# A change to a kernel

A Trainium2 kernel in Tile. Each change is traced through the code before it is run; then its result is given, and at the end why.

## The inputs

From the reference program:

~~~python
D_MODEL = 1024
BATCH = 1
SEQ = 1024
DEPTH = 1
HEAD_DIM = 64
MIX_WIDTH = D_MODEL
SB_WIDTH = MIX_WIDTH // 2
SB_HEADS = SB_WIDTH // HEAD_DIM
DF_V_DIM = 2 * HEAD_DIM
DF_WIDTH = MIX_WIDTH - SB_WIDTH
DF_HEADS = DF_WIDTH // DF_V_DIM
DF_QK_WIDTH = DF_HEADS * 2 * HEAD_DIM
IN_PROJ_WIDTH = 3 * SB_WIDTH + 2 * DF_QK_WIDTH + DF_WIDTH
SCALE = HEAD_DIM ** -0.5
Q_BLOCK = 128
ALIBI_SLOPES = tuple(2.0 ** (-8.0 * (h + 1) / DF_HEADS) for h in range(DF_HEADS))
N_GROUPS = 4
EXPERTS_PER_GROUP = 4
N_EXPERTS = N_GROUPS * EXPERTS_PER_GROUP
TOP_K_IN_GROUP = 2
D_EXPERT = D_MODEL // 2
PLE_DIM = 256
NORM_EPS = 1e-6
kernel_name = 'hymba_stickbreak_diffattn_hmoe_ple'
_drawn_inputs = setup_inputs
def setup_inputs(seed: int = 0) -> dict:
    key = jax.random.key(seed)
    ks = jax.random.split(key, 23)
    f32 = jnp.float32
    def nrm(k, shape, scale):
        return jax.random.normal(k, shape, f32) * scale
    def gain(k, shape):
        return 1.0 + 0.02 * jax.random.normal(k, shape, f32)
    return {
        'x': nrm(ks[0], (BATCH, SEQ, D_MODEL), 1.0),
        'p': nrm(ks[1], (DEPTH, BATCH, SEQ, PLE_DIM), 1.0),
        'g_mix': gain(ks[2], (DEPTH, D_MODEL)),
        'w_in': nrm(ks[3], (DEPTH, D_MODEL, IN_PROJ_WIDTH), D_MODEL ** -0.5),
        'lambda_q1': nrm(ks[4], (DEPTH, HEAD_DIM), 0.1),
        'lambda_k1': nrm(ks[5], (DEPTH, HEAD_DIM), 0.1),
        'lambda_q2': nrm(ks[6], (DEPTH, HEAD_DIM), 0.1),
        'lambda_k2': nrm(ks[7], (DEPTH, HEAD_DIM), 0.1),
        'g_sb_out': gain(ks[8], (DEPTH, SB_WIDTH)),
        'g_df_out': gain(ks[9], (DEPTH, DF_V_DIM)),
        'w_out': nrm(ks[10], (DEPTH, MIX_WIDTH, D_MODEL), MIX_WIDTH ** -0.5),
        'g_ffn': gain(ks[11], (DEPTH, D_MODEL)),
        'w_router_group': nrm(ks[12], (DEPTH, D_MODEL, N_GROUPS), D_MODEL ** -0.5),
        'b_router_group': nrm(ks[13], (DEPTH, N_GROUPS), 0.01),
        'w_router_expert': nrm(ks[14], (DEPTH, D_MODEL, N_EXPERTS), D_MODEL ** -0.5),
        'b_router_expert': nrm(ks[15], (DEPTH, N_EXPERTS), 0.01),
        'w_expert_gate': nrm(ks[16], (DEPTH, N_EXPERTS, D_MODEL, D_EXPERT), D_MODEL ** -0.5),
        'w_expert_up': nrm(ks[17], (DEPTH, N_EXPERTS, D_MODEL, D_EXPERT), D_MODEL ** -0.5),
        'w_expert_down': nrm(ks[18], (DEPTH, N_EXPERTS, D_EXPERT, D_MODEL), D_EXPERT ** -0.5),
        'g_ple': gain(ks[19], (DEPTH, D_MODEL)),
        'w_ple_gate': nrm(ks[20], (DEPTH, D_MODEL, D_MODEL), D_MODEL ** -0.5),
        'w_ple_proj': nrm(ks[21], (DEPTH, PLE_DIM, D_MODEL), PLE_DIM ** -0.5),
        'g_final': gain(ks[22], (D_MODEL,)),
    }
def setup_inputs(seed=0):
    import zlib
    import numpy as np
    out = dict(_drawn_inputs(seed))
    spreads = {}
    factors = {'lambda_q2': 3.162,
     'g_sb_out': 3.092,
     'g_df_out': 3.678,
     'g_ffn': 2.993,
     'b_router_group': 5.89,
     'b_router_expert': 8.0,
     'g_ple': 8.0,
     'g_final': 2.828}
    for name, (base, spread) in spreads.items():
        noise = np.random.default_rng([zlib.crc32(name.encode()), seed]).standard_normal(out[name].shape)
        drawn = base * np.exp(spread * noise) if base else spread * noise
        out[name] = __import__('jax').numpy.asarray(drawn.astype(out[name].dtype))
    for name, factor in factors.items():
        out[name] = (out[name] * factor).astype(out[name].dtype)
    return out
~~~

## The kernel

This version passes the check below. Parts that the changes do not touch are left out, as marked.

~~~python
import math
from contextlib import ExitStack
import concourse.bass as bass
import concourse.tile as tile
from concourse import mybir
FT = mybir.dt.float32
FR = mybir.dt.float32r
BF = mybir.dt.bfloat16
I32 = mybir.dt.int32
AF = mybir.ActivationFunctionType
OP = mybir.AluOpType
AX = mybir.AxisListType.X
PSUM = bass.MemoryType.PSUM
DRAM = bass.MemoryType.DRAM
D = 1024
S = 1024
NB = S // 128
# ... lines 18 to 31 left out
def scatter(k, out, idx, src, before):
    i = k.nc.gpsimd.indirect_dma_start(out=out, out_offset=bass.IndirectOffsetOnAxis(ap=idx, axis=0),
                                       in_=src, in_offset=None)
    for o in before:
        k.tc.declare_no_dep(i.ins, o.ins, reason="other rows")
# ... lines 37 to 40 left out
def rstd_steps(nc, pool, ss, n, shape, tag):
    v = pool.tile(shape, FT, name="rs_v", tag=tag + "v")
    i = pool.tile(shape, I32, name="rs_i", tag=tag + "i")
    y = pool.tile(shape, FT, name="rs_y", tag=tag + "y")
    t = pool.tile(shape, FT, name="rs_t", tag=tag + "t")
    u = i.bitcast(FT)
    yield y
    nc.vector.tensor_scalar(v, ss, 1.0 / n, EPS, op0=OP.mult, op1=OP.add)
# ... lines 49 to 51 left out
    one = shape[-1] == 1
# ... lines 53 to 59 left out
    nc.vector.tensor_scalar(y.bitcast(I32), i, -1.0, float(0x5F1FFFF9), op0=OP.mult, op1=OP.add)
# ... lines 61 to 63 left out
    nc.vector.tensor_scalar(t, t, -0.703952253, 0.703952253 * 2.38924456, op0=OP.mult, op1=OP.add)
# ... lines 65 to 69 left out
    nc.vector.tensor_scalar(u, t, 0.375, -1.25, op0=OP.mult, op1=OP.add)
    yield
    if one:
        nc.vector.tensor_scalar(u, u, t, 1.875, op0=OP.mult, op1=OP.add)
# ... lines 74 to 76 left out
    else:
        mul(u, u, t)
        yield
        nc.vector.scalar_tensor_tensor(y, u, 1.875, y, op0=OP.add, op1=OP.mult)
        yield
def rstd_of(nc, pool, ss, n, shape, tag):
    steps = rstd_steps(nc, pool, ss, n, shape, tag)
# ... lines 84 to 105 left out
def lambdas(k):
# ... lines 107 to 118 left out
    nc.vector.scalar_tensor_tensor(lam, ls[:, 1:2], -k.lam0, ls[:, 0:1], op0=OP.add, op1=OP.subtract)
# ... lines 120 to 136 left out
    ps = pp.tile([128, 4, 128], FT, name="tpa")
# ... lines 138 to 161 left out
def group_items(k, W, spans, evac):
    nc = k.nc
    items = []
    for s0, s1 in spans:
        half, o = divmod(s0, 512)
        n = s1 - s0
        st = {}
        def mm(c0, s0=s0, s1=s1, half=half, o=o, n=n, st=st):
            if c0 == 0:
                st["ps"] = k.pmm.tile([128, 512], FT, name="mm", bufs=2)
            ps = st["ps"][:, :n]
# ... lines 173 to 183 left out
    return items
HALVES = ((0, 512), (512, 1024))
QUARTERS = ((0, 256), (256, 512), (512, 768), (768, 1024))
ROWS2 = ((0, 64), (64, 128))
def evac_k(k, P):
    nc = k.nc
    def f(s0, s1, ps):
        s = slice(s0, s1)
        for i, (a, b) in enumerate(ROWS2):
            oa, ob = ROWS2[1 - i]
            nc.scalar.activation(P.K[i][a:b, s], ps[a:b], AF.Copy)
            nc.vector.tensor_tensor(P.K[i][oa:ob, s], ps[a:b], P.K[i][a:b, s].bitcast(FT), OP.subtract)
    return f
def evac_q(k, P, scale):
    nc = k.nc
    def f(s0, s1, ps):
        s = slice(s0, s1)
        for i, (a, b) in enumerate(ROWS2):
            oa, ob = ROWS2[1 - i]
            nc.scalar.activation(P.Qh[i][a:b, s], ps[a:b], AF.Copy, scale=scale)
            nc.vector.scalar_tensor_tensor(P.Ql[i][a:b, s], ps[a:b], scale, P.Qh[i][a:b, s].bitcast(FT),
                                           op0=OP.mult, op1=OP.subtract)
            nc.sync.dma_start(P.Qh[i][oa:ob, s].bitcast(FT), P.Qh[i][a:b, s].bitcast(FT))
            nc.sync.dma_start(P.Ql[i][oa:ob, s].bitcast(FT), P.Ql[i][a:b, s].bitcast(FT))
    return f
def evac_v(k, P):
    nc = k.nc
    def f(s0, s1, ps):
        n = (s1 - s0) // 128
        b0 = s0 // 128
        vt = k.wk.tile([128, 512], FT, name="vt", bufs=1)
        nc.scalar.activation(vt[:, :n * 128], ps, AF.Copy)
        pt = k.pmm.tile([128, 4, 128], FT, name="mm", bufs=2)
        def turn():
            for j in range(n):
                nc.tensor.transpose(pt[:, j, :], vt[:, j * 128:(j + 1) * 128], k.ident)
            with k.tc.high_priority(offset=k.boost):
                if P.df:
                    split(nc, P.V[0][:, b0:b0 + n, :], P.V[1][:, b0:b0 + n, :], pt[:, :n])
                else:
                    p4 = pt.rearrange("p j (h d) -> p j h d", h=2)
                    for h in range(2):
                        split(nc, P.V[h][:, b0:b0 + n, 0:64], P.V[h][:, b0:b0 + n, 64:128], p4[:, :n, h, :])
        P.turns.append(turn)
    return f
def pair(k, p):
    P = Ctx()
    P.df, h = divmod(p, 4)
    P.h = h
    P.ch = 4 * P.df + h
    P.slope = 2.0 ** (-2.0 * (h + 1))
    if P.df:
        P.cols = (2048 + h * 128, 1536 + h * 128, 2560 + h * 128)
        P.qscale = 0.125 / P.slope
    else:
        P.cols = (512 + h * 128, h * 128, 1024 + h * 128)
        P.qscale = 0.125
    P.W = {}
    P.turns = []
    return P
PAIR_TILES = [f"{n}{i}" for n in ("K", "Qh", "Ql", "V") for i in range(2)]
def alloc_pair(k, P, pool):
    P.K = [pool.tile([128, S], FR, name=f"K{i}") for i in range(2)]
    P.Qh = [pool.tile([128, S], FR, name=f"Qh{i}") for i in range(2)]
    P.Ql = [pool.tile([128, S], FR, name=f"Ql{i}") for i in range(2)]
    P.V = [pool.tile([128, NB, 128], FR, name=f"V{i}") for i in range(2)]
def weights_item(k, P, i, eng=None):
    def f():
        P.W[i] = load_w(k, P.cols[i], eng)
    return (0.0, f)
def value_projection(k, P):
    g = group_items(k, lambda: P.W[2], HALVES, evac_v(k, P))
    turn = (0.45, lambda: P.turns.pop(0)())
    return g[:4] + [turn], g[4:] + [turn]
def key_query_projection(k, P):
    items = group_items(k, lambda: P.W[0], HALVES, evac_k(k, P))
    items.append(weights_item(k, P, 2))
    return items + group_items(k, lambda: P.W[1], HALVES, evac_q(k, P, P.qscale))
def chunks_of(n):
    if n <= 512:
        return [(0, n)]
    w = (n // 128 + 1) // 2 * 128
    return [(0, n - w), (n - w, n)]
def scores(k, P, c, i, c0, c1, mask):
    nc = k.nc
    z = k.pz.tile([128, 512], FT, name="z", bufs=3)
    w = c1 - c0
    wm = max(w, 256)
    q = slice(i * 128, (i + 1) * 128)
    nc.tensor.matmul(z[:, :wm], P.Qh[c][:, q], P.K[c][:, c0:c0 + wm], start=True, stop=False)
    nc.tensor.matmul(z[:, :wm], P.Ql[c][:, q], P.K[c][:, c0:c0 + wm], start=False, stop=not mask)
    if mask:
        nc.tensor.matmul(z[:, w - 128:w], k.identb, k.maskb, start=False, stop=True)
    return z[:, :w]
def turn_rows(k, pr, rows, g, W):
    nc = k.nc
    ps = k.ptp.tile([128, 2, 2, 128], FT, name="tp", bufs=2)
    hi = k.wt.tile([128, 2, 2, 128], FR, name="wth")
    lo = k.wt.tile([128, 2, 2, 128], FR, name="wtl")
    for jj in range(2):
        j = 2 * g + jj
        for ii in range(2):
            if j <= 2 * pr + ii:
                nc.tensor.transpose(ps[:, jj, ii, :], rows[ii][:, j * 128:(j + 1) * 128], k.ident)
    with k.tc.high_priority(offset=k.boost):
        if g < pr:
            split(k.nc, hi, lo, ps)
        else:
            nc.gpsimd.memset(hi[:, 1, 0, :].bitcast(FT), 0.0)
            nc.gpsimd.memset(lo[:, 1, 0, :].bitcast(FT), 0.0)
# ... lines 294 to 299 stand in the diff
    items = []
    st = {}
    ch = chunks_of(n)
    for c0, c1 in reversed(ch):
        def f(c0=c0, c1=c1):
            if c1 == n:
                st["b"] = k.rows.tile([128, S], FT, name="row")
                st["k"] = k.rows.tile([128, S], FT, name="keep", bufs=2)
            beta, keep = st["b"], st["k"]
            z = scores(k, P, h, i, c0, c1, c1 == n)
            nc.scalar.activation(keep[:, c0:c1], z, AF.Sigmoid, scale=-1.0)
# ... lines 311 to 317 stand in the diff
    return items
def df_row_items(k, P, i, out):
    nc = k.nc
    n = (i + 1) * 128
    ch = chunks_of(n)
    items = []
    es, rs = [], []
    off = (NB - 1 - i) * 128
    for c in range(2):
        st = {}
        for x, (c0, c1) in enumerate(ch):
            def f(c=c, x=x, c0=c0, c1=c1, st=st):
                if x == 0:
                    st["row"] = (k.rows.tile([128, S], FT, name="keep", bufs=2) if c
                                 else k.rows.tile([128, S], FT, name="row"))
                    st["m"] = k.wk.tile([128, 4], FT, name="dfm", bufs=6)
                row, m = st["row"], st["m"]
                z = scores(k, P, c, i, c0, c1, False)
                nc.vector.tensor_tensor_reduce(row[:, c0:c1], z, k.dist[:, off + c0:off + c1], scale=1.0,
                                               scalar=-3e38, op0=OP.add, op1=OP.max, accum_out=m[:, x:x + 1])
                if x < len(ch) - 1:
                    return
                if len(ch) == 2:
                    nc.vector.tensor_tensor(m[:, 0:1], m[:, 0:1], m[:, 1:2], OP.max)
                nc.vector.tensor_scalar(m[:, 2:3], m[:, 0:1], -P.slope, None, op0=OP.mult)
                nc.scalar.activation(row[:, :n], row[:, :n], AF.Exp, scale=P.slope, bias=m[:, 2:3],
                                     accum_out=m[:, 3:4])
                r = k.wk.tile([128, 1], FT, name="dfr", bufs=6)
                nc.vector.reciprocal(r, m[:, 3:4])
                if c == 1:
                    nc.vector.tensor_tensor(r, r, k.neglam, OP.mult)
                es.append(row)
                rs.append(r)
                if c == 0:
                    nc.scalar.activation(row[:, :n], row[:, :n], AF.Copy, scale=r)
                else:
                    nc.vector.scalar_tensor_tensor(es[0][:, :n], row[:, :n], r, es[0][:, :n],
                                                   op0=OP.mult, op1=OP.add)
                    out.append(es[0])
            items.append(((c1 - c0) / 512 * 0.43, f))
    return items
def attend_items(k, P):
    nc = k.nc
    units = []
    for pr in range(NB // 2):
        for h in range(1 if P.df else 2):
            rows = []
            score = []
            for ii in range(2):
                if P.df:
                    score += df_row_items(k, P, 2 * pr + ii, rows)
                else:
                    score += sb_row_items(k, P, h, 2 * pr + ii, rows)
            units.append((pr, h, rows, score))
    OT = {}
    def value_items(pr, h, rows):
        W = {}
        st = {}
        nj = 2 * pr + 2
        def turn(g):
            turn_rows(k, pr, rows, g, W)
        def value(g):
            if g == 0:
                st["po"] = k.pv[:, 0:256]
            po = st["po"]
            hi, lo = W.pop(g)
            for jj in range(2):
                j = 2 * g + jj
# ... lines 386 to 395 stand in the diff
                OT[pr] = k.wk.tile([128, 256], FT, name="ot", bufs=3)
            ot = OT[pr]
            with k.tc.high_priority(offset=k.boost):
                if P.df:
                    nc.scalar.activation(ot, po, AF.Copy)
                else:
                    (a, b), (oa, ob) = ROWS2[h], ROWS2[1 - h]
                    t = k.wk.tile([128, 256], FT, name="ofold", bufs=2)
                    nc.scalar.activation(t[a:b], po[oa:ob], AF.Copy)
                    nc.vector.tensor_tensor(ot[a:b], po[a:b], t[a:b], OP.add)
        np = 6 if P.df else 4
        T = [(0.43, lambda g=g: turn(g)) for g in range(pr + 1)]
        V = [(np * 0.15, lambda g=g: value(g)) for g in range(pr + 1)]
        out = [T[0]]
        for g in range(pr):
            out += [T[g + 1], V[g]]
        return out, V[pr]
    items = list(units[0][3])
    late = None
    ends = {}
    for u, (pr, h, rows, _) in enumerate(units):
        nxt = list(units[u + 1][3]) if u + 1 < len(units) else []
        if late is not None:
            nxt.insert(min(1, len(nxt)), late[0])
            if late[1] is not None:
                nxt.insert(min(3, len(nxt)), (0.11, late[1]))
                ends[units[u - 1][0]] = len(items) + len(nxt)
        items += nxt
        body, tail = value_items(pr, h, rows)
        items += body
        if u == 0:
            ends["v"] = len(items)
        fin = (lambda pr=pr: finish_o(k, OT[pr], P, pr)) if P.df or h == 1 else None
        late = (tail, fin)
    items += [late[0], (0.11, late[1])]
    return items, ends
def run_items(*streams):
    tot = [sum(c for c, _ in s) or 1.0 for s in streams]
    pos = [0] * len(streams)
    done = [0.0] * len(streams)
    while True:
        live = [i for i in range(len(streams)) if pos[i] < len(streams[i])]
        if not live:
            return
        i = min(live, key=lambda x: (done[x] + 0.5 * streams[x][pos[x]][0]) / tot[x])
        c, f = streams[i][pos[i]]
        f()
        done[i] += c
        pos[i] += 1
def finish_o(k, ot, P, pr):
    nc = k.nc
    q = slice(pr * 256, (pr + 1) * 256)
    nc.sync.dma_start(k.oT_d[P.ch][:, q], ot)
    if P.df or P.ch:
        sq = k.wk.tile([128, 256], FT, name="sq", bufs=2)
    else:
        sq = k.sums[:, q]
    nc.scalar.activation(sq, ot, AF.Square)
    if not P.df:
        if P.ch:
            nc.gpsimd.tensor_tensor(k.sums[:, q], k.sums[:, q], sq, OP.add)
        if P.ch < 3:
            return
        sq = k.sums[:, q]
    ps = k.pz.tile([128, 512], FT, name="z", bufs=3)
    for i in range(2):
        nc.tensor.matmul(ps[:, i:i + 1], sq[:, i * 128:(i + 1) * 128], k.ones, start=True, stop=True)
    nc.scalar.activation(k.ss[:, 2 * pr:2 * pr + 2, max(P.ch - 3, 0)], ps[:, 0:2], AF.Copy,
                         scale=1.0 if P.df else 0.25)
def distances(k):
    nc = k.nc
    k.dist = k.ac.tile([128, S], FT, name="sums")
    nc.gpsimd.iota(k.dist, pattern=[[1, S]], base=-(S - 128), channel_multiplier=-1,
                   allow_small_or_imprecise_dtypes=True)
    big = k.rows.tile([128, S], FT, name="row")
    nc.vector.tensor_scalar(big, k.dist, 0.0, NEG, op0=OP.is_gt, op1=OP.mult)
    nc.vector.tensor_tensor(k.dist, k.dist, big, OP.add)
def first_pair(k, P, pa, pp):
    nc = k.nc
    k.xt, k.ht = {}, {b: pa.tile([128, D], FT, name="ht", bufs=8) for b in range(NB)}
    row, g = pa.tile([1, D], FT, name="grow", bufs=1), pa.tile([128, D], FT, name="gmix", bufs=1)
    for b in range(2):
        load_x(k, pa, b)
        if b == 0:
            nc.sync.dma_start(row, k.g_mix)
    consts(k, pa)
    nc.gpsimd.partition_broadcast(g, row, channels=128)
    raw = []
    for b in range(2, 4):
        raw.append(load_raw(k, P.cols[b - 2]))
        load_x(k, pa, b)
    ss = [pa.tile([128, 1], FT, name="ss1", bufs=8) for _ in range(NB)]
    steps = [rstd_steps(nc, pa, x, D, [128, 1], f"a{i}") for i, x in enumerate(ss)]
    r = [next(x) for x in steps]
    ps, do, by_vector = {}, {}, (2, 3, 5)
    def ahead(b, n=99):
        for _, _ in zip(range(n), steps[b]):
            pass
    def scaled(b):
        if b in by_vector:
            list(normed(k, b, r[b], g, 1))
        else:
            nc.scalar.activation(k.ht[b], k.ht[b], AF.Copy, scale=r[b])
    def gain(b):
        if b not in by_vector:
            gained(k, b, g)
    square(k, pa, 0, ss[0])
    square(k, pa, 1, ss[1])
    ahead(0, 6)
    for _ in steps[0]:
        ahead(1, 1)
    whi = [split_hi(k, raw[0])]
    wlo = [split_lo(k, raw[0], whi[0], nc.gpsimd)]
    for c, _ in zip((0, 4), normed(k, 0, r[0], g, 2)):
        ahead(1, 1)
        ps[0, c] = turned(k, pp, 0, c)
    ahead(1)
    for c in (0, 4):
        do[0, c] = halves(k, 0, c, ps[0, c])
        do[0, c][0]()
    square(k, pa, 2, ss[2])
    gain(2)
    n1 = normed(k, 1, r[1], g, 2)
    for c in (0, 4):
        next(n1)
        ps[1, c] = turned(k, pp, 1, c)
        do[0, c][1]()
    for c in (0, 4):
        do[1, c] = halves(k, 1, c, ps[1, c])
        do[1, c][0]()
    whi.append(split_hi(k, raw[1]))
    wlo.append(split_lo(k, raw[1], whi[1], nc.gpsimd))
    square(k, pa, 3, ss[3])
    gain(3)
    for c in (0, 4):
        ahead(2, 2)
        do[1, c][1]()
    P.W = dict(enumerate(zip(whi, wlo)))
    for b in (4, 5):
        load_x(k, pa, b)
    ev = (evac_k(k, P), evac_q(k, P, P.qscale))
    K, Q = ([f for _, f in group_items(k, lambda i=i: P.W[i], QUARTERS, ev[i])] for i in range(2))
    def block(b):
        ahead(b)
        scaled(b)
    def turn(b):
        for c in (0, 4):
            do[b, c] = halves(k, b, c, turned(k, pp, b, c))
    def split_up(b, c):
        for f in do[b, c]:
            f()
    def begin(b):
        square(k, pa, b, ss[b])
        gain(b)
        if b + 2 < NB:
            load_x(k, pa, b + 2)
    for q in range(4):
        at = {x: [] for x in range(9)}
        for i in range(2):
            b = 2 * q + 2 + i
            if b < NB:
                at[1 + i].append(lambda b=b: block(b))
                at[5 + i].append(lambda b=b: turn(b))
                for c in (0, 4):
                    at[5 + i].append(lambda b=b, c=c: split_up(b, c))
                if b + 2 < NB:
                    at[i].append(lambda b=b: begin(b + 2))
                    for x in range(i + 1, 9):
                        at[x].append(lambda b=b: ahead(b + 2, 1))
        for x in range(8):
            for f in at[x]:
                f()
            (K[4 * q + x] if x < 4 else Q[4 * q + x - 4])()
        for f in at[8]:
            f()
def phase_attention(k, moe, pq):
    nc, tc = k.nc, k.tc
    k.boost = 150
    k.right = ExitStack()
    st = ExitStack()
    out = OutPhase(k)
    hp = out.pool("hT", 1)
    k.hT = [[hp.tile([128, 4, 512], FR, name=f"hT{h}{x}") for x in range(2)]
            + [hp.tile([128, NC, 512], BF, name=f"hT{h}2")] for h in range(2)]
    out.hp = hp
    k.wp = k.right.enter_context(tc.tile_pool(name="wp", bufs=2, side="right"))
    qk0 = k.base
    k.pmm = out.pool("pmm", 2, space=PSUM)
    Ps = [pair(k, p) for p in range(8)]
    start = ExitStack()
    pa = start.enter_context(tc.tile_pool(name="pa", bufs=2))
    pp = start.enter_context(tc.tile_pool(name="pap", bufs=4, space=PSUM))
    P = Ps[0]
    alloc_pair(k, P, qk0)
    with tc.manual_schedule(engines={mybir.EngineType.DVE, mybir.EngineType.Activation, mybir.EngineType.PE, mybir.EngineType.Pool}):
        first_pair(k, P, pa, pp)
    weights_item(k, P, 2)[1]()
    start.close()
    pool = lambda name, bufs, **kw: st.enter_context(
        tc.tile_pool(name=name, bufs=bufs, reuse_waits="tile", **kw))
    k.ac = c1 = pool("ac", 1)
    k.wk = pool("wk", 2)
    k.rows = pool("rows", 4)
    k.wt = pool("wt", 3)
    qk = [pool("qk1", 1), qk0]
    k.pz = pool("pz", 3, space=PSUM)
    k.ptp = pool("ptp", 2, space=PSUM)
# ... lines 603 to 609 stand in the diff
        P = Ps[p]
        if p == 4:
            distances(k)
            lambdas(k)
        items, ends = attend_items(k, P)
        if p == 7:
            v0, v1 = value_projection(k, P)
            wo = out_weights(k)
            with tc.issue_after(anchor[0].ins), tc.issue_after(anchor[1].ins):
                out.constants()
            run_items(items[:ends["v"]], v0, wo[:4])
            out.space(0)
            run_items(items[ends["v"]:ends[0]], v1, wo[4:])
            out.space(1)
            mid = ends[0] + 2
            run_items(items[ends[0]:mid])
            out.normed(0)
            run_items(items[mid:ends[1]], out.items(0)[1:])
            run_items(items[ends[1]:], out.items(1) + out.items(2))
            break
        if p == 0:
            anchor = k.last_hi, k.last_lo
        Q = Ps[p + 1]
        v0, v1 = value_projection(k, P)
        alloc_pair(k, Q, qk[p % 2])
        weights_item(k, Q, 0)[1]()
        run_items(items[:ends["v"]], v0)
        weights_item(k, Q, 1)[1]()
        run_items(items[ends["v"]:ends[1]], v1)
        run_items(items[ends[1]:], key_query_projection(k, Q))
    k.right.close()
    st.close()
    k.shared = False
    k.pq = pq.enter_context(tc.tile_pool(name="pq", bufs=2, space=PSUM, reuse_waits="tile"))
    out.own_banks()
    k.ppp = k.ctx.enter_context(tc.tile_pool(name="ple", bufs=2, reuse_waits="tile"))
    moe.start()
    ple_weights(k, moe.wp)
    for b in range(3, NB):
        if b == 5:
            moe.weights(1, nc.gpsimd)
            moe.load(2)
            moe.load_down(1)
            moe.load_down(2)
        run_items(out.items(b))
    out.tail(NB - 1)
    out.routes(NB - 1)
    return out
def out_weights(k):
    nc = k.nc
    k.woh, k.wol = [], []
    def f(c):
        raw = k.wp.tile([128, D], FT, name="wraw", bufs=2)
        nc.sync.dma_start(raw, k.w_out[0, c * 128:(c + 1) * 128, :])
        k.woh.append(k.base.tile([128, D], FR, name=f"woh{c}", tag=PAIR_TILES[c]))
        k.wol.append(k.base.tile([128, D], BF, name=f"wol{c}", tag=f"wol{c}"))
        nc.scalar.activation(k.woh[c], raw, AF.Copy)
        nc.vector.tensor_tensor(k.wol[c], raw, k.woh[c].bitcast(FT), OP.subtract)
    return [(1.0, lambda c=c: f(c)) for c in range(NC)]
class OutPhase:
    def __init__(self, k):
        self.k, self.st = k, ExitStack()
        self.wk = self.pool("dwk", 2)
        k.rt = self.pool("rt", 2)
        self.O, self.X1, self.rs, self.lg = {}, {}, {}, {}
    def pool(self, name, bufs, **kw):
        return self.st.enter_context(
            self.k.tc.tile_pool(name=name, bufs=bufs, reuse_waits="tile", side="right", **kw))
    def constants(self):
        k, nc = self.k, self.k.nc
        self.gn = gn = self.wk.tile([128, NC], FT, name="gn", bufs=1)
        with nc.allow_non_contiguous_dma(reason="gains by feature"):
            nc.sync.dma_start(gn[:, 0:4], k.g_sb_out[0].rearrange("(c p) -> p c", p=128))
            nc.sync.dma_start(gn[:, 4:5], k.g_df_out[0].rearrange("(p o) -> p o", o=1))
        nc.vector.tensor_scalar(gn[:, 4:5], gn[:, 4:5], 1.0 - (0.8 - 0.6), None, op0=OP.mult)
        route_consts(k)
        k.shared = True
        k.bank = self.bank
    def space(self, half):
        k, hp = self.k, self.hp
        tile = lambda t, x, n=2: hp.tile([128, n, D], t, name=f"od{half}{x}", tag=f"hT{half}{x}")
        a, b = tile(FT, 0), tile(FR, 1)
        if half:
            self.xt2 = [a[:, 0], a[:, 1]]
            self.x1T = b.rearrange("p a b -> p (a b)").rearrange("p (c x q) -> p c x q", c=NC, x=2)
            c = tile(FT, 2)
            self.h2 = [c[:, 0], c[:, 1]]
        else:
            self.oraw = [a[:, 0], a[:, 1]]
            self.onh = [b[:, 0], b[:, 1]]
            c = tile(BF, 2, 4)
            self.onl = [c[:, 0], c[:, 1]]
            self.gf = c[:, 2:4].rearrange("p a b -> p (a b)").bitcast(FT)
            k.nc.sync.dma_start(self.gf, bcast(k.g_ffn, D))
    def bank(self, tag):
        k = self.k
        shape = [128, 512]
        if k.shared:
            return (k.pz.tile(shape, FT, name="z", bufs=3) if tag == "sm"
                    else k.ptp.tile(shape, FT, name="tp", bufs=2))
        return self.pb.tile(shape, FT, name="d" + tag, bufs=2)
    def own_banks(self):
        self.pb = self.st.enter_context(self.k.tc.tile_pool(name="db", bufs=2, space=PSUM, reuse_waits="tile"))
    def scales(self, qt):
        k, nc, wk = self.k, self.k.nc, self.wk
        self.rs[qt] = rstd_of(nc, wk, k.ss[:, 2 * qt:2 * qt + 2, :], 128, [128, 2, 5], "o")
    def normed(self, b):
        k, nc, wk = self.k, self.k.nc, self.wk
        if b % 2 == 0:
            self.scales(b // 2)
        rs = self.rs[b // 2]
        cols = lambda t: t.rearrange("p (c q) -> p c q", c=NC)
        raw = cols(self.oraw[b % 2])
        nc.sync.dma_start(raw, k.oT_d[:, :, b * 128:(b + 1) * 128].rearrange("c p s -> p c s"))
        sc = lambda i: rs[:, b % 2, i:i + 1].to_broadcast([128, 128])
        bc = self.bank("t")
        nc.tensor.transpose(bc[:, 0:128], sc(0), k.ident)
        for c in range(4):
            nc.vector.scalar_tensor_tensor(raw[:, c, :], raw[:, c, :], self.gn[:, c:c + 1], bc[:, 0:128],
                                           op0=OP.mult, op1=OP.mult)
        bc = self.bank("t")
        for i in range(4):
            nc.tensor.transpose(bc[:, i * 128:(i + 1) * 128], sc(1 + i), k.ident)
        nc.vector.scalar_tensor_tensor(raw[:, 4:8, :], raw[:, 4:8, :], self.gn[:, 4:5],
                                       bc.rearrange("p (c q) -> p c q", c=4), op0=OP.mult, op1=OP.mult)
        oh, ol = cols(self.onh[b % 2]), cols(self.onl[b % 2])
        split(nc, oh, ol, raw, nc.gpsimd if b > 1 else nc.vector)
        self.O[b] = oh, ol
    def proj_items(self, b):
        k, nc = self.k, self.k.nc
        st = {}
        def mm(hf, c0):
            oh, ol = self.O[b]
            ov = top(oh)
            f = slice(hf * 512, (hf + 1) * 512)
            if hf == 0 and c0 == 0:
                self.X1[b] = xt = self.xt2[b % 2]
                nc.sync.dma_start(xt, k.x[0, b * 128:(b + 1) * 128, :])
            if c0 == 0:
                st["ps"] = k.pmm.tile([128, 512], FT, name="mm", bufs=2)
            ps, xt = st["ps"], self.X1[b]
            for c in range(c0, c0 + 2):
                nc.tensor.matmul(ps, oh[:, c, :], k.woh[c][:, f], start=(c == 0), stop=False)
                nc.tensor.matmul(ps, ov[:, c, :], k.wol[c][:, f], start=False, stop=False)
                nc.tensor.matmul(ps, ol[:, c, :], top(k.woh[c])[:, f], start=False, stop=(c == NC - 1))
            if c0 == NC - 2:
                nc.vector.tensor_tensor(xt[:, f], ps, xt[:, f], OP.add)
                if hf:
                    nc.sync.dma_start(k.x1_d[b * 128:(b + 1) * 128, :], xt)
        return [(1.3, lambda hf=hf, c0=c0: mm(hf, c0)) for hf in range(2) for c0 in range(0, NC, 2)]
    def items(self, b):
        pre = []
        if b == 0:
            pre.append((0.5, lambda: self.normed(0)))
        p = self.proj_items(b)
        if b + 1 < NB:
            p.insert(1, (0.5, lambda: self.normed(b + 1)))
        if b:
            at = (2, 5) if b == NB - 1 else (5, 7)
            p.insert(at[0], (2.7, lambda: self.tail(b - 1)))
            p.insert(at[1], (0.5, lambda: self.routes(b - 1)))
        if b == NB - 1:
            p.insert(9, (0.9, lambda: self.turn(b, 0)))
        return pre + p
    def turn(self, b, c):
        k, nc = self.k, self.k.nc
        x1, xT = self.X1[b], self.x1T
        f = slice(c * 128, c * 128 + 512)
        tp = self.bank("t")
        for j in range(4):
            nc.tensor.transpose(tp[:, j * 128:(j + 1) * 128], x1[:, (c + j) * 128:(c + j + 1) * 128], k.ident)
        split(nc, xT[:, c:c + 4, 0, :], xT[:, c:c + 4, 1, :], tp.rearrange("p (c q) -> p c q", c=4))
        if b == NB - 1:
            if c == 0:
                self.sq = self.wk.tile([128, 2], FT, name="sq2", bufs=1)
            nc.scalar.activation(self.h2[b % 2][:, f], x1[:, f], AF.Square, accum_out=self.sq[:, c // 4:c // 4 + 1])
    def tail(self, b):
        k, nc, wk = self.k, self.k.nc, self.wk
        x1, xT = self.X1[b], self.x1T
        last = b == NB - 1
        for c in range(4 if last else 0, NC, 4):
            self.turn(b, c)
        ps = self.bank("sm")[0:40, 0:256]
# ... lines 793 to 797 left out
        if last:
            ss = self.sq[:, 0:1]
            nc.vector.tensor_tensor(ss, ss, self.sq[:, 1:2], OP.add)
# ... lines 801 to 808 left out
def route_consts(k):
# ... lines 810 to 813 left out
    with nc.allow_non_contiguous_dma(reason="router weights"):
# ... lines 815 to 817 left out
    nc.vector.tensor_tensor(wr, wr, gc[:, :, None].to_broadcast([128, NC, 20]), OP.mult)
# ... lines 819 to 828 left out
    with nc.allow_non_contiguous_dma(reason="gains by feature"):
# ... lines 830 to 835 left out
    nc.vector.tensor_scalar(k.wt16, k.io, -1.0, 16.0, op0=OP.mult, op1=OP.add)
# ... lines 837 to 862 left out
def route(k, b, lg, rstd):
# ... lines 864 to 870 left out
    nc.vector.scalar_tensor_tensor(L, L, rstd, k.br, op0=OP.mult, op1=OP.add)
# ... lines 872 to 883 left out
    nc.vector.tensor_tensor(Lm.rearrange("p (g e) -> p g e", g=4), E.rearrange("p (g e) -> p g e", g=4),
                            pen[:, :, None].to_broadcast([128, 4, 4]), OP.add)
# ... lines 886 to 889 left out
    nc.vector.scalar_tensor_tensor(L2, o1, -3e30, Lm, op0=OP.mult, op1=OP.add)
# ... lines 891 to 895 left out
    nc.vector.tensor_scalar(den, e21, 1.0, None, op0=OP.add)
# ... lines 897 to 900 left out
    nc.vector.tensor_tensor(A, o1, o2, OP.add)
    rk = k.bank("sm")
    nc.tensor.matmul(rk[:, 0:16], k.tri, A, start=True, stop=False)
    nc.tensor.matmul(rk[:, 0:16], k.onesb, k.acum, start=False, stop=True)
    nc.vector.tensor_tensor(k.acum, k.acum, A, OP.add)
    put = []
    for i, o in enumerate((o1, o2)):
# ... lines 908 to 913 left out
        nc.vector.tensor_tensor(ids, o[:, None, :].to_broadcast([128, 2, 16]),
                                k.tok[:, i, b, :, None].to_broadcast([128, 2, 16]), OP.mult)
# ... lines 916 to 920 left out
    nc.vector.tensor_tensor(k.slots, k.slots, rk[:, 32:96].rearrange("p (s a e) -> p s a e", s=2, a=2), OP.add)
    for i, o in enumerate((o1, o2)):
        nc.gpsimd.tensor_copy(k.chose[:, i, b, :], o)
def route_tail(k, rt):
    nc, cp = k.nc, k.cp
    tile = lambda s, nm, t=FT: rt.tile(s, t, name="cn_" + nm, bufs=1)
    over = lambda x: x[:, :, None].to_broadcast([128, 16, 16])
    along = lambda x: x[:, None, :].to_broadcast([128, 16, 16])
    M = [tile([128, 16, 16], f"m{x}") for x in range(2)]
    cnt = k.bank("sm")
# ... lines 931 to 933 left out
    nc.vector.scalar_tensor_tensor(v, k.slots[:, :, 1, :], 128.0, k.slots[:, :, 0, :], op0=OP.mult, op1=OP.add)
# ... lines 935 to 938 left out
    nc.vector.scalar_tensor_tensor(v, v, 2.0 * S, none, op0=OP.add, op1=OP.add)
# ... lines 940 to 949 left out
    P = tile([128, 16, 16], "p")
# ... lines 951 to 973 left out
def route_rest(k, rt, n, P, M):
    nc, cp = k.nc, k.cp
    tile = lambda s, nm, t=FT: rt.tile(s, t, name="cn_" + nm, bufs=1)
    over = lambda x: x[:, :, None].to_broadcast([128, 16, 16])
    along = lambda x: x[:, None, :].to_broadcast([128, 16, 16])
# ... lines 979 to 985 left out
    nc.vector.tensor_tensor(cmp, n[:, :, None].to_broadcast([128, 16, 7]),
                            thr[:, None, :].to_broadcast([128, 16, 7]), OP.is_gt)
# ... lines 988 to 992 left out
    nc.vector.tensor_tensor_scan(ce, c, z.to_broadcast([128, 16]), 0.0, op0=OP.add, op1=OP.add)
# ... lines 994 to 1004 left out
    nc.vector.scalar_tensor_tensor(k.sk, cs, 128.0, k.sk, op0=OP.mult, op1=OP.add)
# ... lines 1006 to 1025 left out
def ple_back(k, parts, bank, out):
    nc = k.nc
    ph, pw = parts
    pv, wv = top(ph), top(k.plh)
    for hf in range(2):
        f = slice(hf * 512, (hf + 1) * 512)
        ps = bank()
        for c in range(2):
            nc.tensor.matmul(ps, ph[:, c], k.plh[:, c, f], start=(c == 0), stop=False)
            nc.tensor.matmul(ps, pv[:, c], k.pll[:, c, f], start=False, stop=False)
# ... lines 1036 to 1039 left out
def rest_rows(group):
    step = 64 if REST[group[0]] > 32 else 32
    return [(t, x * step, REST[t]) for x, t in enumerate(group)]
class Moe:
    def __init__(self, k):
        self.k, self.st = k, ExitStack()
        self.XT, self.W, self.Wd, self.E, self.raw, self.rawd = {}, {}, {}, {}, {}, {}
    def pool(self, name, bufs, **kw):
        return self.st.enter_context(self.k.tc.tile_pool(name=name, bufs=bufs, reuse_waits="tile", **kw))
    def banks(self):
        self.pgu = self.pool("mgu", 2, space=PSUM)
        self.py = self.pool("mpy", 1, space=PSUM)
    def fetch(self, idx):
        k, n = self.k, idx.shape[0]
# ... lines 1054 to 1057 left out
    def turn(self, xr, rows, places, c):
# ... lines 1059 to 1063 left out
        for t, lo, n, p0 in places:
# ... lines 1065 to 1067 left out
            with k.tc.high_priority(offset=150):
                nc.scalar.activation(hi[s], src, AF.Copy)
                last = nc.vector.tensor_tensor(bl[s], src, hi[s].bitcast(FT), OP.subtract)
        return last
# ... lines 1072 to 1127 left out
    def weights_down(self, i, eng=None):
# ... lines 1129 to 1131 left out
        wh, wl = wp.tile([128, D], FR, name="mdh"), wp.tile([128, D], BF, name="mdl")
        split(nc, wh, wl, self.rawd.pop(i), eng)
        self.Wd[i] = wh, wl
# ... lines 1135 to 1139 left out
        ps = self.pgu.tile([128, 2, CAP], FT, name="gu")[:, :, 0:n]
# ... lines 1141 to 1156 left out
    def down(self, i, hid, ya, yb):
# ... lines 1158 to 1161 left out
        wh, wl = self.Wd.pop(i)
        hh, hl = hid
        hv, wv = top(hh), top(wh)
        first, last = f == 0, f == 3
        S2 = [slice(hf * 512, (hf + 1) * 512) for hf in range(2)]
        out, pairs = [], []
        for a, b, s in zip(ya, yb, S2):
            out.append(lambda s=s, a=a: mm(a, hh[:, 0:128], wh[:, s], start=first, stop=False))
            for x in (0, 256):
                u, v = slice(x, x + 256), slice(s.start + x, s.start + x + 256)
                out.append(lambda a=a, u=u, v=v: mm(a[:, u], hv[:, 0:128], wl[:, v], start=False, stop=False))
                out.append(lambda a=a, u=u, v=v: mm(a[:, u], hl[:, 0:128], wv[:, v], start=False, stop=last and u.start > 0))
            def both(s=s, b=b, stop=last and b is yb[0]):
                mm(b[0:r], hh[:, m], wh[:, s], start=first, stop=last and b is yb[1])
                mm(b[64:64 + r], hv[:, m], wl[:, s], start=first, stop=stop)
            pairs.append(both)
        def rest():
            mm(yb[0][0:r], hl[:, m], wv[:, S2[0]], start=False, stop=last)
            mm(yb[1][64:64 + r], hl[:, m], wv[:, S2[1]], start=False, stop=last)
        def three(x):
            mm(yb[x][0:r], hh[:, m], wh[:, S2[x]], start=first, stop=last)
            for i in range(2):
                p, y = 32 + 32 * i, yb[i]
                if x == 0:
                    mm(y[p:p + r], hv[:, m], wl[:, S2[i]], start=first, stop=False)
                else:
                    mm(y[p:p + r], hl[:, m], wv[:, S2[i]], start=False, stop=last)
# ... lines 1189 to 1191 left out
    def finish(self, t, ya, yb):
# ... lines 1193 to 1196 left out
        with k.tc.high_priority(offset=150):
            for hf in range(2):
# ... lines 1199 to 1203 left out
                if r:
                    p1 = 64 if r > 32 else 32 + 32 * hf
                    nc.scalar.activation(ob[0:r, s], yb[hf][p1:p1 + r], AF.Copy)
                    nc.vector.tensor_tensor(ob[0:r, s], ob[0:r, s], yb[hf][0:r], OP.add)
# ... lines 1208 to 1256 left out
def top(t):
    v = t.bitcast(BF)
    if len(t.shape) == 2:
        return v.rearrange("p (n two) -> p n two", two=2)[:, :, 1]
    return v.rearrange("p c (n two) -> p c n two", two=2)[:, :, :, 1]
def phase_rest(k):
    nc, tc = k.nc, k.tc
    with tc.tile_pool(name="rs", bufs=1) as sp, tc.tile_pool(name="rp", bufs=1, space=PSUM) as pp:
# ... lines 1265 to 1269 left out
        with tc.For_i(0, n, 1) as i:
# ... lines 1271 to 1273 left out
            nc.vector.tensor_scalar(base, k.sk[:, bass.ds(i, 1)], -1.0, -1.0, op0=OP.mult, op1=OP.add)
# ... lines 1275 to 1278 left out
            nc.vector.tensor_scalar(wi[:, 0:8], it[:, 0:8], b1[:, 0:1], None, op0=OP.add)
            nc.vector.tensor_scalar(wi[:, 8:12], it[:, 0:4], b1[:, 1:2], None, op0=OP.add)
            mine = sp.tile([128, 16], FT, name="r_m")
            nc.vector.tensor_scalar(mine, k.io, ek, None, op0=OP.is_equal)
            sel = sp.tile([128, 2 * NB, 16], FT, name="r_c")
            nc.vector.tensor_tensor(sel, k.chose.rearrange("p i b e -> p (i b) e"),
                                    mine[:, None, :].to_broadcast([128, 2 * NB, 16]), OP.mult)
            key = sp.tile([128, 2 * NB], FT, name="r_k")
            nc.vector.reduce_sum(key, sel, axis=AX)
            nc.vector.scalar_tensor_tensor(key, k.rank.rearrange("p i b -> p (i b)"), 1.0, key,
                                           op0=OP.add, op1=OP.mult)
            nc.vector.tensor_scalar(key, key, base, None, op0=OP.add)
# ... lines 1291 to 1300 left out
            nc.vector.scalar_tensor_tensor(tv[:, 0:1], none, k.it[:, 0:1], tv[:, 0:1], op0=OP.mult, op1=OP.add)
            nc.vector.scalar_tensor_tensor(tv[:, 0:1], none, float(CAP * NE), tv[:, 0:1], op0=OP.mult, op1=OP.add)
            nc.vector.tensor_scalar(tv[:, 1:2], tv[:, 1:2], 128.0, 2.0 * S, op0=OP.mult, op1=OP.add)
            nc.vector.tensor_tensor(ti, tv[:, 1:2], tv[:, 0:1], OP.add)
# ... lines 1305 to 1353 left out
def phase_final(k):
    nc, tc = k.nc, k.tc
    with tc.tile_pool(name="fk", bufs=2, reuse_waits="tile") as wk, \
            tc.tile_pool(name="fq", bufs=2, space=PSUM, reuse_waits="tile") as pq, \
            tc.tile_pool(name="fp", bufs=3, space=PSUM, reuse_waits="tile") as pp:
        PP = {KEPT: k.kept}
        parts = k.parts
        bank = lambda: pq.tile([128, 512], FT, name="pq")
# ... lines 1362 to 1370 left out
        def front(b):
            x2 = X2[b]
            for i, yg in enumerate(Y.pop(b)):
                nc.vector.scalar_tensor_tensor(x2, yg, k.wts[:, i, b:b + 1], x2, op0=OP.mult, op1=OP.add)
# ... lines 1375 to 1384 left out
        def gate(b):
# ... lines 1386 to 1395 left out
            for x, (at, n) in enumerate(cuts):
# ... lines 1397 to 1405 left out
                eng.tensor_tensor(gt[:, f], X2[b][:, f], gt[:, f], OP.add)
                nc.scalar.activation(o[:, f], gt[:, f], AF.Square, accum_out=ss[:, x:x + 1])
                if x:
                    nc.vector.tensor_tensor(ss[:, 0:1], ss[:, 0:1], ss[:, x:x + 1], OP.add)
# ... lines 1410 to 1436 left out
def hybrid_kernel(tc, ins, out, dbg={}):
    k = Ctx()
    k.tc, k.nc = tc, tc.nc
    for n, a in ins.items():
# ... lines 1441 to 1444 left out
    with ExitStack() as ctx:
# ... lines 1446 to 1460 left out
        bank = lambda: k.pq.tile([128, 512], FT, name="pq")
# ... lines 1462 to 1471 left out
        out.st.close()
        k.keep = keep = ctx.enter_context(tc.tile_pool(name="keep", bufs=1, side="right", reuse_waits="tile"))
# ... lines 1474 to 1476 left out
        for f in todo:
            last = f()
        with k.tc.issue_after(last.ins):
# ... lines 1480 to 1485 left out
        moe.st.close()
# ... lines 1487 to 1492 left out
def kernel(**inputs):
# ... lines 1494 to 1500 left out
    for name in _INS:
        a = _np.ascontiguousarray(inputs[name])
        arrays[f"in_{name}_dram"] = a
        args[name] = nc.dram_tensor(f"in_{name}_dram", a.shape, _mybir.dt.from_np(a.dtype),
                                    kind="ExternalInput").ap()
    outs = []
    for i, (shape, dtype) in enumerate(_OUTS):
        dt = _mybir.dt.from_np(_np.dtype(dtype))
        outs.append(nc.dram_tensor(f"out_{i}_dram", shape, dt, kind="ExternalOutput").ap())
# ... lines 1510 to 1513 left out
~~~

## The check

Each version is built for the chip and then run in the instruction-level simulator with its race detector on. The run must end, and the outputs must be finite and agree with the reference within bounds. A version can fail by a data race, a semaphore race, a deadlock, NaN or inf, wrong values, a read of memory that it has not written, or a refusal by the build. The simulator fills memory that was never written with NaN and refuses most reads of bytes that still belong to an earlier tile. Tile gives a tile its slot at its first write; tiles of one tag take their slots in the order in which the code first writes them, while other ready work may be reordered; a deadlock over slots is found when the kernel is built.

## Change 1, to the kernel above

~~~diff
--- before.py
+++ after.py
@@ -294,6 +294,9 @@
             split(nc, hi[:, 0], lo[:, 0], ps[:, 0])
             split(nc, hi[:, 1, 1, :], lo[:, 1, 1, :], ps[:, 1, 1, :])
     W[g] = hi, lo
+def apart(k, i, mine, other):
+    k.tc.add_to_no_dep_group(mine, i.ins)
+    k.tc.declare_no_dep(i.ins, group=other, reason="other columns")
 def sb_row_items(k, P, h, i, out):
     nc = k.nc
     n = (i + 1) * 128
@@ -311,7 +314,8 @@
             nc.scalar.activation(beta[:, c0:c1], z, AF.Sigmoid)
             if c0 == 0:
                 a = keep[:, :n][:, ::-1]
-                nc.vector.tensor_tensor_scan(a, a, k.zeros.to_broadcast([128, n]), 1.0, op0=OP.mult, op1=OP.add)
+                scan = nc.vector.tensor_tensor_scan(a, a, k.zeros.to_broadcast([128, n]), 1.0, op0=OP.mult, op1=OP.add)
+                apart(k, scan, "scan", "pv")
                 nc.gpsimd.tensor_tensor(beta[:, :n - 1], beta[:, :n - 1], keep[:, 1:n], OP.mult)
                 out.append(beta)
         items.append(((c1 - c0) / 512 * 0.43, f))
@@ -386,10 +390,10 @@
                 wh, wl = (t[:, jj].rearrange("p a b -> p (a b)") for t in (hi, lo))
                 v0, v1 = (P.V[0][:, j, :], P.V[1][:, j, :]) if P.df else (P.V[h][:, j, :], None)
                 first, last = j == 0, j == nj - 1
-                nc.tensor.matmul(po, v0, wh, start=first, stop=False)
-                nc.tensor.matmul(po, v0, wl, start=False, stop=last and not P.df)
+                apart(k, nc.tensor.matmul(po, v0, wh, start=first, stop=False), "pv", "scan")
+                apart(k, nc.tensor.matmul(po, v0, wl, start=False, stop=last and not P.df), "pv", "scan")
                 if P.df:
-                    nc.tensor.matmul(po, v1, wh, start=False, stop=last)
+                    apart(k, nc.tensor.matmul(po, v1, wh, start=False, stop=last), "pv", "scan")
             if g < pr:
                 return
             if h == 0:
@@ -603,7 +607,7 @@
     k.ppv = pool("ppv", 1, space=PSUM)
     k.pv = k.ppv.tile([128, 512], FT, name="pv", bufs=1)
     k.zeros = k.pv[:, 511:512]
-    nc.vector.memset(k.zeros, 0.0)
+    k.tc.add_to_no_dep_group("scan", nc.vector.memset(k.zeros, 0.0).ins)
     k.sums = c1.tile([128, S], FT, name="sums")
     k.ss = c1.tile([128, NB, 5], FT, name="ss")
     for p in range(8):
~~~

### Trace

1. The diff, hunk by hunk.
- Hunk 1: new helper `apart(k, i, mine, other)`; it puts instruction `i` into group `mine` and declares no dependency between `i` and group `other`.
- Hunk 2: the VectorE scan in `sb_row_items` joins "scan" and is declared apart from "pv". It reads and writes `keep` (SBUF, pool `rows`) and reads `k.zeros` (PSUM, column 511 of `k.pv`).
- Hunk 3: the two or three matmuls of `value` join "pv" and are declared apart from "scan". They write `po = k.pv[:, 0:256]` and read `P.V` and `hi`, `lo`.
- Hunk 4: `nc.vector.memset(k.zeros, 0.0)` joins "scan".
No shape, pool, tag or index changes; no engine instruction is added or removed.

2. The memory involved. `k.pv = k.ppv.tile([128, 512], FT, name="pv", bufs=1)` holds 512 × 4 = 2048 bytes per partition, exactly one bank. `po` is bytes 0..1023 on all 128 partitions. `k.zeros = k.pv[:, 511:512]` is bytes 2044..2047 on all 128 partitions. The bytes are disjoint; the bank and all four quadrants are common. The Trainium skill, page "PSUM — Partial Sum Buffer", states that two engines on the same bank and quadrant at once collide even at different addresses, that a TensorE write against a VectorE read is such a pair, and that the guard has to be by bank and quadrant, not by address. The reason "other columns" therefore does not make the pair safe.

3. The waits that go. Before the change Tile serialises any two engines on one bank within a tensor, so each scan was ordered with each `value` matmul. The declaration is made from both sides: a new scan against all matmuls traced so far, a new matmul against all scans traced so far and the memset. Every scan–matmul edge is gone. Question: does another chain of data still order each pair?

4. Item order for pair p = 0 (`P.df` = 0). Units are (pr, h) = (0,0), (0,1), (1,0), (1,1) ... (3,1).
- u = 0 start: `items = list(units[0][3])`: rows i = 0 (n = 128) and i = 1 (n = 256), one chunk each, scans s0, s1.
- u = 0 loop: `late` is None; `nxt` = scores of unit 1, scans s2, s3; body = `[T[0]]`; tail = value(0) of unit 0.
- u = 1: `nxt` = scores of unit 2 (i = 2, n = 384; i = 3, n = 512), with `nxt.insert(min(1, len(nxt)), late[0])`. Order: row with s4, value of unit 0, row with s5, then turn(0) of unit 1.
So the four matmuls of value(unit 0) are traced between s4 and s5.

5. What orders value(unit 0)? It reads `hi`, `lo` from `turn_rows`, whose transposes read `rows[ii]`, the `beta` tiles written by `nc.gpsimd.tensor_tensor(beta[:, :n - 1], ..., keep[:, 1:n], OP.mult)` after s0 and s1. That chain places s0 and s1 before these matmuls; the scans of a unit's own rows stay ordered.
s4 and s5 are another matter. s4 needs its `keep` written by `nc.scalar.activation(keep[:, c0:c1], z, AF.Sigmoid, scale=-1.0)`, which needs the `scores` matmuls into `z`. No input of value(unit 0) descends from s4.

6. Does the slot rotation close it? `keep` has `bufs=2`: the keep of s4 takes a slot freed after the GpSimd product of an earlier row, which says nothing about value matmuls. `row` has 4 slots: rows 0..3 fill them, row 4 waits for the release of a row, after the transposes in turn(0) of unit 0. That puts the `beta` write of row 4 after those transposes, not s4 before or after value(unit 0). `z` has `bufs=3`: later score matmuls wait for ScalarE's sigmoids, not for the scan. `wt` has 3 slots, and this is the first turn. No slot wait links s4 to those matmuls.

7. Does queue order close it? `split` of unit 0's turn uses VectorE, by analogy with the printed hi/lo pairs; its body is left out. If it stands behind s4 in the VectorE queue, s4 precedes value(unit 0) by way of the semaphore on `lo`. Then s5 is the candidate: s5 comes after the split, and one tie to TensorE is its score matmuls. The Trainium skill, page "TensorE: Matmul & The Clock Gate", states that matmuls start and end in program order. If value(unit 0) is queued ahead of row 5's score matmuls, s5 follows it through z, sigmoid, keep. Both closures hold together only if the split falls after s4 and no scan lies between it and that point; in the trace turn(0) of unit 0 comes before s4, and the split carries `high_priority(offset=k.boost)`. With the split ahead of s4, s4 and value(unit 0) both merely follow it, and the split does not order them: scores of row 4 precede the value matmuls on TensorE, and s4 runs after those scores, that is, in the same window.

8. A middle trip. Unit (1,0), u = 2: `nxt` holds the scores of unit (1,1), scans s6, s7, then body = T0, T1, V0. V0 writes `po` after the split of T0, which in trace order follows s7 on VectorE; that one may be closed by queue order. The late values are not: value tail of unit (1,0) is inserted at position 1 of the scores of unit (2,0), where i = 4, n = 640, `chunks_of` gives (0,256), (256,640). Reversed, the first item has c0 = 256 and no scan; the tail follows; then the c0 = 0 item scans, after its scores, which follow the tail on TensorE if the scheduler keeps that order. For pr ≥ 2 the order may survive; for pr ≤ 1 rows, single-chunk, the scan sits directly before the late value, as in step 7. This recurs at u = 1 and u = 2 of each of pairs 0..3.

9. The memset. It is apart from the matmuls now, yet scans join the same group "scan" and are declared apart only from "pv", so the write-then-read edge from the memset to s0 stays. Through s0, `beta`, the transposes and the split, the memset precedes the first value matmul. No unwritten read of column 511.

10. Values. `start=first` clears written-bits over the bank but leaves the data, so column 511 stays 0.0. The readers of `po`, `nc.scalar.activation(ot, po, AF.Copy)` and the fold, belong to neither group and keep their edges to matmuls and scans. Pairs 4..7 run no scans; the last scans of pair 3 precede that pair's last values by the chain of step 5.

11. Weighing. Operands, space and slots are unchanged, and removing edges adds no cycle. The bytes are disjoint, so a pure address check would find nothing. The bank is shared, and the late value matmuls of unit 0 likely have no ordering with the scan of row i = 2 in pair 0. The expected first failure is a PSUM bank conflict between a TensorE write to `k.pv[:, 0:256]` and the VectorE read of `k.pv[:, 511:512]`, reported as a data race.

Verdict before the run: it fails with a data race (chance of passing: 17 in 100).

### Result

The version failed with a data race.

~~~text
PsumBankConflict: PSUM bank conflict (core 0): PE WRITE(pv_698) and the earlier DVE READ(pv_698) both use PSUM bank 5, partitions 0-31, and nothing orders them: the earlier instruction is DVE instruction #146 and engine PE is only synchronized with DVE instructions through #145.
Prior Instruction I-843 : DVE TensorScalarPtr wait:S[Activation_49]>=65 out=[dt.float32@keep_836_set+511:[[1024, 128], [-1, 512]]] in=[dt.float32@keep_836_set+511:[[1024, 128], [-1, 512]], 1, dt.float32@pv_698_set+511:[[512, 128], [0, 512]]] op0=AluOpType.mult reverse0=False op1=AluOpType.add reverse1=False apply_transpose=False is_tensor_scalar_addr=False is_scalar_tensor_tensor=True is_tensor_tensor_scan=True negate_second_output=False  update:S[DVE_49]++1
Current Instruction I-867 :  PE Matmult wait:S[Activation_49]>=66 out=[dt.float32@pv_698_set:[[512, 128], [1, 256]]] in=[dt.float32r@wth_846_set:[[512, 128], [1, 256]], dt.float32r@V1_103_set:[[1024, 128], [1, 128]]] start_tensor_calc=True stop_tensor_calc=False tile_size=(128, 128) tile_position=(0, 0) 
~~~

## Trying a fix

Step 2 found it. DVE I-843, #146, is the 512-wide scan of row i = 3 reading `pv_698` column 511; PE I-867 is the first `V1_103` value matmul writing columns 0..255. The synchronization reaches only #145. The zero operand needs to leave that bank.

~~~diff
--- before.py
+++ after.py
@@ -607,8 +607,8 @@
     k.ppv = pool("ppv", 1, space=PSUM)
     k.pv = k.ppv.tile([128, 512], FT, name="pv", bufs=1)
-    k.zeros = k.pv[:, 511:512]
-    k.tc.add_to_no_dep_group("scan", nc.vector.memset(k.zeros, 0.0).ins)
     k.sums = c1.tile([128, S], FT, name="sums")
     k.ss = c1.tile([128, NB, 5], FT, name="ss")
+    k.zeros = k.ss[:, NB - 1, 4:5]
+    k.tc.add_to_no_dep_group("scan", nc.vector.memset(k.zeros, 0.0).ins)
     for p in range(8):
         P = Ps[p]
~~~

Scans then touch only SBUF, so the removed edges protect nothing shared. `k.ss[:, NB - 1, 4:5]` is first needed by pair 7, after the scans of pairs 0..3, and its later ScalarE write keeps its dependency. No byte or bank is added, and all 8 banks were taken. Risks are the earlier first write of `ss`, over space of the closed `pa` pool, and a left-out reader of `k.zeros`. Both look small, so a pass is expected. Chance of passing: 89 in 100.

The patched version passed the check.

The pass confirms the build, the values and the absence of a reported conflict; the patched version was not run on a chip. The patch cures the fault: scans read `k.zeros` from SBUF, so no PSUM bank is shared, and the freedom the change sought stays. `apart` now has no shared memory to declare on and could be dropped, which no run tested. That no left-out line uses `k.zeros` was a guess.

## Why change 1 failed

Rule (the Trainium skill, "PSUM — Partial Sum Buffer"): two engines on one bank and quadrant must be ordered, even on disjoint columns.

In the earlier passing kernel the scan and the `value` matmuls kept Tile's dependencies on `k.pv`; `apart` declares them away.

On a chip (not run), an overlap in time would raise `PSUM_COLLISION`, status 1004, and the scan could read wrong values, by the same page.

The trace in hindsight. The forecast before the first run was right. Steps 2 and 3 decided it: one bank, every scan–matmul edge removed.

Step 7 is false in "s4 precedes value(unit 0) by way of the semaphore on `lo`": the first matmul of `value` reads `wh`, not `wl`, and I-867 waits only on Activation. That step rested on the left-out `split`, as did step 8's "may be closed by queue order".

Step 11 named row i = 2 (n = 384) against unit 0. The message shows width 512 and `V1_103`, likely s5 against unit 1, a pair the trace never tested. Step 9 guessed how the groups treat the memset edge. No second fault showed in the patched version.

To carry over. When a change declares two engines independent on a PSUM tile because they touch other columns, check whether both accesses share a bank and quadrant. Then test each pair of accesses, the first matmul of a group included, by everything that orders it: the waits on the operands that this instruction itself reads, the waits for slots and for other users of the bank, and what each engine's queue has already waited for. A wait that only a later matmul of the group needs does not cover the first.
